# A change to a kernel

A Trainium2 kernel in raw Bass. Each change is traced through the code before it is run; then its result is given, and at the end why.

## The inputs

From the reference program:

~~~python
D_MODEL = 1024
BATCH = 1
SEQ = 256
DEPTH = 2
CHUNK = 64
Q_BLOCK = 128
NORM_EPS = 1e-6
RWKV_HEADS = 8
RWKV_HEAD_DIM = 64
RWKV_WIDTH = RWKV_HEADS * RWKV_HEAD_DIM
DECAY_LORA = 64
ICLR_LORA = 64
GATE_LORA = 128
DECAY_SCALE = math.exp(-0.5)
LNX_EPS = 64e-5
MLA_HEADS = 8
Q_LORA = 384
KV_LORA = 256
QK_NOPE = 64
QK_ROPE = 32
V_HEAD = 64
ROPE_THETA = 10000.0
D_FF = 2816
N_EXPERTS = 8
TOP_K = 2
D_FF_EXPERT = 3584
N_DENSE = (DEPTH + 1) // 2
N_MOE = DEPTH // 2
SHIFT_SIZES = (RWKV_WIDTH, RWKV_WIDTH, RWKV_WIDTH, DECAY_LORA, ICLR_LORA, GATE_LORA)
REST_SIZES = (Q_LORA, KV_LORA, QK_ROPE, D_MODEL, D_MODEL)
SHIFT_WIDTH = sum(SHIFT_SIZES)
IN_WIDTH = SHIFT_WIDTH + sum(REST_SIZES)
HEAD_DIM = 64
A_HEADS = 8
IDX_HEADS = 4
IDX_DIM = 64
TOPK_MAX = 256
B_HEADS = 4
B_VDIM = 2 * HEAD_DIM
D_A = A_HEADS * HEAD_DIM
D_B = B_HEADS * B_VDIM
FFN_HIDDEN = -(-8 * D_MODEL // (3 * 256)) * 256
EPS = 1e-6
DENSE_Q_BLOCK = 128
SPARSE_Q_BLOCK = 32
POS_OFFSET_MAX = 4096
def setup_inputs(seed=0):
    out = dict(first_inputs(seed))
    for name, value in second_inputs(seed + 1).items():
        if name != "x":
            out[name + "_2"] = value
    return out
def setup_inputs(seed=0):
    import zlib
    import numpy as np
    out = dict(_drawn_inputs(seed))
    spreads = {}
    factors = {'a0': 3.275,
     'k_k': 4.222,
     'lnx_g': 3.534,
     'lnx_b': 4.752,
     'q_norm': 7.506,
     'kv_norm': 3.501,
     'router_b': 3.096,
     'a_q_norm_2': 8.0,
     'a_k_norm_2': 8.0,
     'idx_k_norm_2': 3.684,
     'b_q_norm_2': 4.416,
     'b_k_norm_2': 4.991,
     'b_subln_2': 3.488}
    for name, (base, spread) in spreads.items():
        noise = np.random.default_rng([zlib.crc32(name.encode()), seed]).standard_normal(out[name].shape)
        drawn = base * np.exp(spread * noise) if base else spread * noise
        out[name] = __import__('jax').numpy.asarray(drawn.astype(out[name].dtype))
    for name, factor in factors.items():
        out[name] = (out[name] * factor).astype(out[name].dtype)
    return out
~~~

## The kernel

This version passes the check below. Parts that the changes do not touch are left out, as marked.

~~~python
import math
from contextlib import ExitStack
import numpy as np
import concourse.bass as bass
import concourse.mybir as mybir
F32 = mybir.dt.float32
I32 = mybir.dt.int32
ALU = mybir.AluOpType
ACT = mybir.ActivationFunctionType
AX = mybir.AxisListType
P = 128
T = 256
TT = T // P
D = 1024
KD = D // P
# ... lines 16 to 22 left out
SHIFT_M = 14
SHIFT_W = SHIFT_M * P
FF = 2816
FF_E = 3584
EXPERTS = 8
FW = 256
# ... lines 29 to 37 left out
STRIP = 32
# ... lines 39 to 47 left out
LATE = NS * STRIP - 3 * STRIP
FE = 512
CHUNKS_E = FF_E // FE
WIDE = 5
WAYS = 512
# ... lines 53 to 110 left out
    def put(name, a, rows=slice(0, P)):
        at, w = CONST[name]
# ... lines 113 to 154 left out
        self.n, self.pos, self.done, self.per = n, 0, [0] * n, 0
# ... lines 156 to 163 left out
        self.before, self.per = list(self.done), per
# ... lines 165 to 167 left out
        self.done = [b + trips * (d - b) for b, d in zip(self.before, self.done)]
def build(nc, A, out):
    ctx = ExitStack()
    with ctx:
        def sb(name, shape, dt=F32):
            return ctx.enter_context(nc.sbuf_tensor(name, shape, dt))
        def sem(name):
            return ctx.enter_context(nc.semaphore(name))
# ... lines 176 to 179 left out
        ones = sb("ones", [P, P])
# ... lines 181 to 183 left out
        sh = sb("sh", [P, SHIFT_M, T])
        qa = sb("qa", [P, 6, T])
        sg = sb("sg", [P, 16, T])
# ... lines 187 to 191 left out
        gain = sb("gain", [P, 8])
# ... lines 193 to 208 left out
        silu_ready = sem("silu_ready")
# ... lines 210 to 221 left out
        h_ready = sem("h_ready")
# ... lines 223 to 229 left out
        merged = sem("merged")
        mod_full, mod_summed, mod_copied = sem("mod_full"), sem("mod_summed"), sem("mod_copied")
        c_in, ident_in, cpad_zeroed = sem("c_in"), sem("ident_in"), sem("cpad_zeroed")
        out_stored = sem("out_stored")
        pos_in = sem("pos_in")
# ... lines 235 to 241 stand in the diff
        index_roped = sem("index_roped")
# ... lines 243 to 252 left out
        x_squared, squares_added = sem("x_squared"), sem("squares_added")
# ... lines 254 to 259 left out
        x_ready = sem("x_ready")
# ... lines 261 to 264 left out
        sent, heard, used_banks = {}, {}, {}
        def one(name):
            sent[name] = sent.get(name, 0) + 1
            return 1
        def counts_of(who):
# ... lines 270 to 272 left out
            def next_of(name, per=1):
                k = heard[who, name] = heard.get((who, name), 0) + per
                return k
            def read_out(key):
                b, k, per = used_banks[key]
                return drained[b], count(k + 1, per)
            def full(key):
                b, k, per = used_banks[key]
                return filled[b], count(k + 1, per)
            def stepped():
# ... lines 283 to 288 stand in the diff
            return drained[used_banks[key][0]]
# ... lines 290 to 296 left out
        def c(name, lo=0, hi=None):
            a, w = CONST[name]
            return con[:, a + lo:a + (w if hi is None else hi)]
        def over(ap, n):
            return ap.unsqueeze(1).to_broadcast([ap.shape[0], n, ap.shape[-1]])
        def each(ap, n):
            return ap.unsqueeze(2).to_broadcast([ap.shape[0], ap.shape[-1], n])
        ident, blk = c("ident"), c("blk")
# ... lines 305 to 308 left out
        def col2(l, name, j=0, n=1):
            i = l * V2_ROWS + V2[name] + j
            return pv[:, 2, i:i + n]
# ... lines 312 to 334 left out
        sq = h
# ... lines 336 to 346 left out
        FT = FF // P
        hidden = tiles(0, FT)
# ... lines 349 to 354 left out
        DOWN_PARTS = [(0, 4), (8, 4), (16, 3)]
        UP_UNITS, DOWN_UNITS = 2 * (FF // FW - 1), D // FW
        UNIT_PIECES = UP_UNITS + DOWN_UNITS * len(DOWN_PARTS)
# ... lines 358 to 399 left out
        qk, qkr = tiles(0, 20), tiles(5, 20)
# ... lines 401 to 407 left out
        pb2 = W4[:, 0:1536].rearrange("p (b n) -> p b n", b=4)
# ... lines 409 to 414 stand in the diff
        ahead, expert_of, taken, nth, keyed = (table(EXPERTS, EXPERTS) for _ in range(5))
# ... lines 416 to 435 left out
        def _(pe):
# ... lines 437 to 439 left out
            def mm(o, lhsT, rhs, start=True, stop=True, last=False, skip=False):
                ins = nc.tensor.matmul(o, lhsT, rhs, start=start, stop=stop, skip_group_check=skip)
                if wide_release and not last:
                    ins.then_inc(wide_used[wide_release.pop(0)], 1)
                elif release and not last:
                    ins.then_inc(ring_used[release.pop(0)], 1)
                return ins
            def take(key):
                b, k, per = used_banks[key] = banks.next()
                if k or per:
                    pe.wait_ge(drained[b], count(k, per))
                return bank[b], filled[b]
# ... lines 452 to 473 left out
            def piece(kc, n=None):
                s, k, per = slots.next()
                n = n or 2048 // kc
                pe.wait_ge(ring_loaded[s], count(k + 1, per) * 16)
                return s, (lambda k0, lo, hi: ring[:, s, k0 * n + lo:k0 * n + hi])
            def contract(o, kt, lhs, rhs):
                for k in range(kt):
                    ins = mm(o, lhs(k), rhs(k), k == 0, k == kt - 1, last=k == kt - 1)
                return ins
# ... lines 483 to 547 left out
            def keep_busy(n):
                key = ("warm", warm[0])
                warm[0] += 1
                t, f = take(key)
                for i in range(n):
                    ins = mm(t[:, 0:P], ident, con[:, 0:P], last=i in (0, n - 1))
                    if i == 0:
                        ins.then_inc(f, 1)
                ins.then_inc(reader_of(key), 1)
            def first_norm_sums(tag):
                place = []
                def pair(p):
                    if p == 0:
                        place.extend(take(tag + (0,)))
                    t, f = place
                    pe.wait_ge(x_squared, next_of("x_squared"))
                    for k in (2 * p, 2 * p + 1):
                        ins = mm(t[:, 0:T], ones[:, :], sq[:, k, :], k == 0, k == KD - 1, last=k == KD - 1)
                    if p == 3:
                        ins.then_inc(f, 1)
                return pair
            def zeroed_columns(key, take=take):
                t, f = take(key)
                mm(t[:, 0:TT], zeros, con[:, 0:TT], True, False, skip=True)
                return t, f
            def column_sums(t, k, src, by, final=False):
# ... lines 574 to 581 stand in the diff
                    ins = mm(t[:, a * P:(a + 1) * P], ncol[:, at + a:at + a + 1].to_broadcast([P, P]), ident, last=True)
                ins.then_inc(f, 1)
            def norm_sums(tag, take=take, single=False):
                def pair(p):
# ... lines 586 to 589 left out
                    if single:
                        pe.wait_ge(squares_added, next_of("squares_added"))
# ... lines 592 to 595 left out
                    else:
# ... lines 597 to 599 left out
                        pe.wait_ge(x_squared, next_of("x_squared", 3))
                        column_sums(t, 4, sq, one_)
                        column_sums(t, 5, sq, one_)
                        pe.wait_ge(x_squared, next_of("x_squared"))
                        column_sums(t, 6, sq, one_)
                        pe.wait_ge(x_squared, next_of("x_squared"))
                    column_sums(t, 7, sq, one_, True).then_inc(f, 1)
# ... lines 607 to 618 stand in the diff
                        column_sums(t1, k, sq, c("eps", 0, 1))
                        ins = column_sums(t1, k, sqg, ones[:, 0:1], k == 7)
                    ins.then_inc(f1, 1)
# ... lines 622 to 630 stand in the diff
            def project_tile(tag, kt, src, at, held):
# ... lines 632 to 636 left out
                contract(t[:, 0:T], kt, lambda k: w(k, m * P, m * P + P), lambda k: src[:, k, :]).then_inc(f, 1)
                if m == 16 // kt - 1:
                    release.append(s)
            def project(tag, kt, src, pair=None, parts=None, mods=0):
                def part(at, k):
                    if parts and at == 0:
                        pe.wait_ge(parts, next_of("merged"))
                    return src[:, k, :]
                n = 2048 // kt
                for q in range(D // n):
                    hand_mods(mods_ahead(q) if mods else 0)
                    s, w = piece(kt)
                    for m in range(n // P):
                        at = q * (n // P) + m
                        t, f = take(tag + (at,))
                        contract(t[:, 0:T], kt, lambda k: w(k, m * P, m * P + P), lambda k: part(at, k)).then_inc(f, 1)
                        if pair and at in (2, 4, 6):
                            pair(at // 2 - 1)
                    release.append(s)
                if pair:
                    pair(3)
            def ffn_up(key, first):
                s1, w1 = piece(8)
                s3, w3 = piece(8)
                for m in range(2):
                    t, f = take(key + (m,))
                    for half, w in ((0, w1), (1, w3)):
                        for k in range(KD):
                            moving = normed_h(k) if first and m == half == 0 else h[:, k, :]
                            ins = mm(t[:, half * T:half * T + T], w(k, m * P, m * P + P), moving,
                                     k == 0, k == KD - 1, last=(half == 1 and k == KD - 1))
                    ins.then_inc(f, 1)
                release.extend([s1, s3])
# ... lines 670 to 720 left out
            def hand_mods(n):
# ... lines 722 to 735 stand in the diff
                for n in range(UP_UNITS):
# ... lines 737 to 762 left out
            def combine(m, o):
                for j in range(NJ):
# ... lines 765 to 771 stand in the diff
                        ins = nc.tensor.transpose(t[:, i * P:(i + 1) * P], h[:, g * 4 + i, a * P:(a + 1) * P], ident)
# ... lines 773 to 857 left out
                for m in range(KD):
# ... lines 859 to 864 left out
                    else:
# ... lines 866 to 874 stand in the diff
            nc.tensor.transpose(t[:, 0:KD], c_rows, ident[0:KD, 0:KD]).then_inc(f, 1)
# ... lines 876 to 888 left out
            first = first_norm_sums(("n1", 0))
# ... lines 890 to 901 left out
            for l in range(2):
# ... lines 903 to 1160 left out
                else:
                    pe.wait_ge(router_in, next_of("router_in", 32))
                    t, f = take(("logit_parts",))
                    for k in range(KD):
# ... lines 1165 to 1172 stand in the diff
                    pe.wait_ge(squared, next_of("squared"))
                    sums(("hn", l, g), blk, n, sq2, take_beside)
# ... lines 1175 to 1181 left out
                def between(u):
                    if u == 5:
                        head_sums(0)
                    elif u == 9:
                        head_sums(1)
                    elif u == 11:
                        index_scores()
                    elif u == 13:
                        head_sums(2)
                    elif u == 18:
                        head_sums(3)
# ... lines 1193 to 1198 stand in the diff
                            held[:] = piece(8, 256)
                        s, w = held
                        t, f = take(("gt", l, m))
                        lo = m % 2 * P
                        contract(t[:, 0:T], KD, lambda k: w(k, lo, lo + P), lambda k: h[:, k, :]).then_inc(f, 1)
# ... lines 1204 to 1212 left out
                for _, n, kind in B2_PIECES:
# ... lines 1214 to 1216 left out
                    if kind == "nat":
                        for a in range(TT):
# ... lines 1219 to 1223 left out
                            between(u)
                            u += 1
                        nat += 1
# ... lines 1227 to 1234 stand in the diff
                        u += 1
                        for a in range(TT):
# ... lines 1237 to 1239 left out
                            if a:
# ... lines 1241 to 1251 stand in the diff
                            u += 1
# ... lines 1253 to 1259 left out
                attention(("A", l),
                          lambda u, a: qkr[side(u), u // 2, a * P:(a + 1) * P],
                          lambda u, n: qkr[side(u), 4 + u // 2, 0:n],
                          lambda hd, kt: avn[:, kt, hd * 64:hd * 64 + 64], side, take_beside, beside_a)
                pe.wait_ge(ysub, next_of("ysub"))
# ... lines 1265 to 1281 stand in the diff
            def fn(o, i, f, **kw):
                return nc.scalar.activation(o, i, f, **kw)
            def square_pair(p):
                fn(sq[:, 2 * p:2 * p + 2, :], x[:, 2 * p:2 * p + 2, :], ACT.Square).then_inc(x_squared, one("x_squared"))
# ... lines 1286 to 1376 left out
            def scale_mods(first, last):
                for n in range(first, last):
                    s, uses = mod_at_slot[n]
                    act.wait_ge(ring_loaded[s], uses * 16)
                    for k in range(KD):
# ... lines 1382 to 1391 stand in the diff
                for n in range(UP_UNITS + DOWN_UNITS):
# ... lines 1393 to 1398 stand in the diff
                        act.wait_ge(x_ready, next_of("x_ready"))
                        square_pair(n - UP_UNITS - 1)
                    act.wait_ge(*full(unit + ("a",)))
                    fn(to[:, 7, :], psum_of(unit + ("a",))[:, 0:P], ACT.Copy).then_inc(first_copied, one("first_copied"))
                    if mods:
                        ahead = n + 1 if n + 1 < UP_UNITS else UP_UNITS + len(DOWN_PARTS) * (n + 2 - UP_UNITS) - 1
                        scale_mods(scaled, mods_until(ahead + 2))
                        scaled = mods_until(ahead + 2)
# ... lines 1407 to 1636 left out
            for l in range(2):
                if l:
                    column_roots(("m1", l, 0), 0)
                def head_squares(i):
                    g, n = HN_GROUPS[i]
                    fn(sq2[:, 0:n, :], qk[:, g:g + n, :], ACT.Square).then_inc(squared, one("squared"))
                def head_roots(i):
                    g, n = HN_GROUPS[i]
                    if i:
                        act.wait_ge(headscaled, len(HN_GROUPS) * l + i)
# ... lines 1647 to 1653 stand in the diff
                    elif u == 8:
                        act.wait_ge(*read_out(("tr", l, 14)))
# ... lines 1656 to 1698 left out
                for _, n, kind in B2_PIECES:
# ... lines 1700 to 1709 left out
                    elif kind == "idx":
                        act.wait_ge(*full(("tr", l, 10)))
                        nc.scalar.activation(qk[:, 10, :], psum_of(("tr", l, 10))[:, 0:T], ACT.Copy
                                             ).then_inc(reader_of(("tr", l, 10)), 1)
                        between(u)
                        u += 1
                        for a in range(TT):
# ... lines 1717 to 1719 left out
                            between(u)
# ... lines 1721 to 1726 stand in the diff
                            between(u)
# ... lines 1728 to 1733 left out
                fn(sq2[:, :, :], oB2[:, :, :], ACT.Square).then_inc(squared, one("squared"))
# ... lines 1735 to 1752 stand in the diff
            gates = Turns(1)
            V = nc.vector
            def tt(o, a, b, op):
                return V.tensor_tensor(o, a, b, op)
            def ts(o, a, s1, s2=None, op0=ALU.mult, op1=ALU.add):
                return V.tensor_scalar(o, a, s1, s2, op0, op1) if s2 is not None else V.tensor_scalar(o, a, s1, None, op0)
# ... lines 1759 to 1769 left out
            def rows_of(key):
                rows = key[:-1] + ("rows",)
                dve.wait_ge(*full(rows))
                return psum_of(rows)[:, 0:T]
            def rows_read(key):
# ... lines 1775 to 1781 stand in the diff
                    inverse_columns(key)
# ... lines 1783 to 1790 stand in the diff
                    return
                dve.wait_ge(x_squared, next_of("x_squared", len(tiles) * (2 if p == 1 else 1)))
                for t in tiles:
                    ins = tt(t[:, 0:2, :], t[:, 0:2, :], t[:, 2 * p:2 * p + 2, :], ADD)
                if until == 1:
                    ins.then_inc(squares_added, one("squares_added"))
# ... lines 1797 to 1804 left out
                    next_of("x_squared", more * len(tiles))
# ... lines 1806 to 1829 left out
                def scaled(u):
                    b, st = u % 2, 12 + 2 * (u % 2)
                    dve.wait_ge(*full(tag + ("s", u)))
                    t = psum_of(tag + ("s", u))
                    stt(sm[:, b, :], t[:, 0:384], scale, mask, MUL, ADD).then_inc(reader_of(tag + ("s", u)), 1)
                    dve.wait_ge(*read_out(tag + ("s", u)))
                    V.tensor_reduce(small[:, st:st + 1], sm[:, b, 0:P], AX.X, ALU.max)
                    V.tensor_reduce(small[:, st + 1:st + 2], sm[:, b, P:3 * P], AX.X, ALU.max).then_inc(dve_step, 1)
                    dve.wait_ge(dve_step, stepped())
                    ts(small[:, st:st + 2], small[:, st:st + 2], -1.0).then_inc(scores_max, one("scores_max"))
# ... lines 1840 to 1903 left out
            def add_late(i):
# ... lines 1905 to 1910 left out
                for k in range(KD // 2):
                    scaled = w[:, (k + KD // 2) * T:(k + KD // 2 + 1) * T]
# ... lines 1913 to 1921 left out
            def add_half(n, width):
# ... lines 1923 to 1929 left out
                if width > 256:
                    ins.then_inc(dve_step, 1)
# ... lines 1932 to 1938 stand in the diff
                    half = KD // 2 if n < UP_UNITS else DOWN_PARTS[part][1]
# ... lines 1940 to 2004 left out
# ... lines 2005 to 2012 stand in the diff
                    more = n + 1 < UNIT_PIECES
                    part = mods_until(n + 2) - 1 if mods and mods_after(n + 2) else None
# ... lines 2015 to 2188 left out
            for l in range(2):
# ... lines 2190 to 2463 left out
                for ms in ((0, 1), (2, 3), (4, 5), (6,), (7,)) if l else ():
# ... lines 2465 to 2474 left out
                        dve.wait_ge(dve_step, stepped())
# ... lines 2476 to 2487 stand in the diff
                    by = rows_of(("m1", 0, 0))
# ... lines 2489 to 2495 stand in the diff
                    ins.then_inc(dve_step, 1)
                    rows_read(("nf", 0))
                    dve.wait_ge(dve_step, stepped())
                    dve.wait_ge(*read_out(("lam",)))
                    for b in range(2):
                        tt(small[:, 8 + b:9 + b], small[:, 5 + 2 * b:6 + 2 * b], small[:, 4 + 2 * b:5 + 2 * b], SUB).then_inc(dve_step, 1)
                        dve.wait_ge(dve_step, stepped())
                        ts(small[:, 8 + b:9 + b], small[:, 8 + b:9 + b], -LAM_INIT[b], op0=ADD).then_inc(dve_step, 1)
# ... lines 2504 to 2585 left out
                for m in range(KD):
# ... lines 2587 to 2590 left out
                    tt(tmp2[:, m % 4, :], t[:, 0:T], sg[:, m, :], MUL).then_inc(reader_of(("ua", l, m)), 1)
                    dve.wait_ge(*read_out(("ua", l, m)))
                    tt(mrg2[:, m, :], mrg2[:, m, :], tmp2[:, m % 4, :], ADD).then_inc(merged, one("merged"))
                for m in range(KD):
# ... lines 2595 to 2615 stand in the diff
            slots, wide_until = Turns(SLOTS), {}
            def load(src, kc, n):
                s, k, per = slots.next()
                if k or per:
                    sp_.wait_ge(ring_used[s], k + reg[0] * per if per else k)
                if s in wide_until:
                    sp_.wait_ge(wide_used[s // 2], wide_until.pop(s))
                sp_.dma_start(ring[:, s, 0:kc * n].rearrange("p (c n) -> p c n", c=kc), src).then_inc(ring_loaded[s], 16)
            def rows(w):
# ... lines 2625 to 2640 left out
            def fast_ffn(w1, w3, w2, mods=False):
                def begin_mods(piece_):
                    if mods and mods_after(piece_):
                        next_modulation(mods_after(piece_))
                for q in range(FF // FW):
                    for half, w in enumerate((w1, w3)):
                        load(rows(w)[:, :, q * FW:(q + 1) * FW], KD, FW)
                        begin_mods(2 * q + half)
                for g in range(DOWN_UNITS):
                    for j, (k0, half) in enumerate(DOWN_PARTS):
                        load(rows(w2)[:, k0:k0 + 2 * half, g * FW:(g + 1) * FW], 2 * half, FW)
                        begin_mods(2 + UP_UNITS + g * len(DOWN_PARTS) + j)
            for l in range(2):
# ... lines 2654 to 2677 left out
                else:
                    sp_.wait_ge(ids_ready, next_of("ids_ready"))
                    for n, (kind, i, k) in enumerate(PIECES):
# ... lines 2681 to 2690 left out
                        for r in range(EXPERTS):
                            if kind == "d":
                                row = i * FE + k // 2 * P
                                for to, col in ((n - 1) % WIDE, 0), (n % WIDE, WAYS):
                                    src = A["moe_w2"][0, bass.ds(expert[r], 1), row:row + P, col:col + WAYS]
                                    sp_.dma_start(wide[to][:, r * WAYS:(r + 1) * WAYS], src.rearrange("o p n -> p (o n)")
                                                  ).then_inc(wide_loaded[to], 16)
                            else:
                                to = n % WIDE
                                src = A["moe_w1" if kind == "g" else "moe_w3"][0, bass.ds(expert[r], 1), k * P:(k + 1) * P, i * FE:(i + 1) * FE]
# ... lines 2701 to 2704 left out
            for l in range(2):
# ... lines 2706 to 2708 left out
                matrix(A["w_up_a_2"][l], 4)
# ... lines 2710 to 2715 stand in the diff
                r = src.shape[0] if len(src.shape) == 2 else 1
# ... lines 2717 to 2777 left out
def kernel(**inputs):
# ... lines 2779 to 2784 left out
    for name in _INS + ["consts"]:
        a = constants() if name == "consts" else _np.ascontiguousarray(inputs[name])
        arrays[f"in_{name}_dram"] = a
        A[name] = nc.dram_tensor(f"in_{name}_dram", a.shape, _mybir.dt.from_np(a.dtype), kind="ExternalInput").ap()
# ... lines 2789 to 2792 left out
~~~

## The check

Each version is built for the chip and then run in the instruction-level simulator with its race detector on. The run must end, and the outputs must be finite and agree with the reference within bounds. A version can fail by a data race, a semaphore race, a deadlock, NaN or inf, wrong values, a read of memory that it has not written, or a refusal by the build. The simulator fills memory that was never written with NaN and refuses most reads of bytes that still belong to an earlier tile. The race detector takes semaphore waits and drains, with what follows from them, as order. Queue order serves between TensorE's matmuls and transposes, except in the row-tile case below; on another engine it does not order a compute instruction's write after an earlier compute instruction's read, whatever the distance. It also counts as data races, when nothing orders them, two engines on one PSUM bank and 32-partition quadrant, reads included; two matmuls from different row tiles of one tiling mode into one bank and quadrant; and two Pool instructions in which different Q7 cores both read or both write the same 16 partitions, the cores being counted from each operand's start partition. A wait on an engine's compute instruction covers its earlier compute instructions. Most reads of SBUF or PSUM bytes last written under another tensor's name are refused, padding included.

## Change 1, to the kernel above

~~~diff
--- before.py
+++ after.py
@@ -235,7 +235,8 @@
         powers_ready = sem("powers_ready")
         probs = sem("probs")
         qnormed = sem("qnormed")
-        scaled_h = sem("scaled_h")
+        scaled_h, scaled_x = sem("scaled_h"), sem("scaled_x")
+        last_copied = sem("last_copied")
         rooted = sem("rooted")
         inverted = sem("inverted")
         roped = sem("roped")
@@ -283,6 +284,8 @@
                 steps[0] += 1
                 return steps[0]
             return reg, count, next_of, read_out, full, stepped
+        def out_rows(first, a, n):
+            return h[:, 2 * a:2 * a + 2, :].rearrange("p j t -> p (j t)") if n == 4 else h[:, first + a, :]
         def psum_of(key):
             return area[used_banks[key][0]]
         def reader_of(key):
@@ -409,6 +412,7 @@
         oA2, oB2 = tiles(18, 4), tiles(19, 4)
         mrg2, tmp2 = tiles(12, 8), tiles(14, 4)
         xg, sqg = tiles(18, 8), sg[:, 0:8, :]
+        x_scaled, row_scale = sg[:, 8:16, :], sh[:, 12, :]
         picked, placed, unpicked = words(16), words(16), words(16)
         keys, ranks, ids, key_of, left, most, more, need = (words(8) for _ in range(8))
         upto, before, base, nth_at, nth_rank = (words(8) for _ in range(5))
@@ -574,8 +578,9 @@
                 for a in range(TT):
                     ins = mm(t[:, a:a + 1], src[:, k, a * P:(a + 1) * P], by, False, final, last=final, skip=True)
                 return ins
-            def norm_rows(key, at, take=take):
-                keep_busy(2)
+            def norm_rows(key, at, take=take, busy=2):
+                if busy:
+                    keep_busy(busy)
                 pe.wait_ge(inverted, next_of("inverted"))
                 t, f = take(key + ("rows",))
                 for a in range(TT):
@@ -607,12 +612,19 @@
                     norm_rows(tag, 2, take)
                     keep_busy(4 if tag[0] in ("n1", "n2") else 2)
                 return pair
+            def late_norm(key, take, sums):
+                def first():
+                    t, f = zeroed_columns(key + (0,), take)
+                    pe.wait_ge(squares_added, next_of("squares_added"))
+                    for k, squares in sums:
+                        if squares:
+                            pe.wait_ge(x_squared, next_of("x_squared", squares))
+                        ins = column_sums(t, k, sq, ones[:, 0:1], k == 7)
+                    ins.then_inc(f, 1)
+                return first, lambda: norm_rows(key, 2, take, 0)
             def two_norm_sums():
-                def pair(p):
-                    if p < 3:
-                        return
-                    (t0, f0), (t1, f1) = zeroed_columns(("nf", 0)), zeroed_columns(("m1", 0, 0))
-                    keep_busy(8)
+                def first():
+                    (t0, f0), (t1, f1) = [zeroed_columns(key, take_beside) for key in (("nf", 0), ("m1", 0, 0))]
                     pe.wait_ge(squares_added, next_of("squares_added"))
                     for k, squares in ((0, 6), (6, 2), (7, 2)):
                         pe.wait_ge(x_squared, next_of("x_squared", squares))
@@ -622,9 +634,7 @@
                     for k in (0, 6, 7):
                         ins = column_sums(t0, k, sq, ones[:, 0:1], k == 7)
                     ins.then_inc(f0, 1)
-                    norm_rows(("m1", 0), 2)
-                    norm_rows(("nf",), 6)
-                return pair
+                return first, lambda: norm_rows(("m1", 0), 2, take_beside, 0)
             def normed_h(k):
                 pe.wait_ge(h_ready, next_of("h_ready"))
                 return h[:, k, :]
@@ -722,14 +732,58 @@
                 for _ in range(n):
                     s, k, _ = slots.next()
                     mod_at_slot[len(mod_at_slot)] = s, k + 1
-            def fast_ffn(key, rows, pair, mods=False):
+            def first_hidden(key, norm):
+                s1, w1 = piece(8)
+                s3, w3 = piece(8)
+                for m in range(2):
+                    t, f = take(key + (m,))
+                    for half, w in ((0, w1), (1, w3)):
+                        for k in range(KD):
+                            if m == half == 0:
+                                pe.wait_ge(scaled_x, next_of("scaled_x"))
+                            ins = mm(t[:, half * T:half * T + T], w(k, m * P, m * P + P), x_scaled[:, k, :],
+                                     k == 0, k == KD - 1, last=(half == 1 and k == KD - 1))
+                        if m == 0:
+                            if half == 1:
+                                ins.then_inc(f, 1)
+                            norm[half]()
+                    if m:
+                        ins.then_inc(f, 1)
+                release.extend([s1, s3])
+                pe.wait_ge(h_ready, next_of("h_ready", KD))
+            def outs(first, n):
+                pe.wait_ge(x_ready, next_of("x_ready", 2 if n > 2 else 1 if first == 4 else 2))
+                if n == 4:
+                    for a in range(TT):
+                        t, f = take(("out", first, a))
+                        for i in range(4):
+                            ins = nc.tensor.transpose(t[:, i * P:(i + 1) * P], x[:, first + i, a * P:(a + 1) * P], ident)
+                        ins.then_inc(f, 1)
+                else:
+                    for a in range(TT):
+                        if first == 6 or a == 0:
+                            t, f = take(("out", first, a))
+                        at = a * T if first < 6 else 0
+                        for i in range(2):
+                            ins = nc.tensor.transpose(t[:, at + i * P:at + (i + 1) * P],
+                                                      x[:, first + i, a * P:(a + 1) * P], ident)
+                        if first == 6 or a:
+                            ins.then_inc(f, 1)
+            def fast_ffn(key, rows, pair, mods=False, norm=None, final=False):
                 def pass_mods(piece_):
                     hand_mods(mods_after(piece_) if mods else 0)
                 def behind(n):
                     pass_mods(n + 2)
                     if mods and n == UNIT_PIECES - 2:
                         folded_columns()
-                ffn_up(key + (0,), True)
+                    if final and n == UNIT_PIECES - 1 - len(DOWN_PARTS):
+                        outs(0, 4)
+                    elif final and n == UNIT_PIECES - 2:
+                        outs(4, 2)
+                if norm:
+                    first_hidden(key + (0,), norm)
+                else:
+                    ffn_up(key + (0,), True)
                 pass_mods(1)
                 pe.wait_ge(*read_out(rows))
                 summed = next_of("token_sums_ready", 1 + len(DOWN_PARTS)) - len(DOWN_PARTS)
@@ -765,7 +819,7 @@
                     ins = mm(o, y_of(j)[:, m * P:(m + 1) * P], pick_out[:, j, :], j == 0, j == NJ - 1,
                              last=j == NJ - 1, skip=True)
                 return ins
-            def experts(norm):
+            def experts():
                 def turned_tokens(a, g):
                     t, f = take(("hnat", a, g))
                     for i in range(4):
@@ -866,9 +920,6 @@
                         ins = combine(m, accum[:, m, :])
                         if m % 2 or m == KD - 2:
                             ins.then_inc(acc_full, one("acc_full"))
-                    if m in (3, 5, 7):
-                        norm(m // 2 - 1)
-                norm(3)
             pe.wait_ge(ident_in, next_of("ident_in", 16))
             pe.wait_ge(c_in, next_of("c_in", 16))
             t, f = take(("c",))
@@ -1165,8 +1216,9 @@
                         r = slice(STRIP * (k % 4), STRIP * (k % 4 + 1))
                         ins = mm(t[r, 0:T], rt[:, k * STRIP:(k + 1) * STRIP], normed_h(k), k < 4, k >= 4, last=True, skip=True)
                     ins.then_inc(f, 1)
-                    experts(two_norm_sums())
-                pe.wait_ge(x_ready, next_of("x_ready", 5))
+                    experts()
+                if l == 0:
+                    pe.wait_ge(x_ready, next_of("x_ready", 5))
             for l in range(2):
                 def head_sums(i):
                     g, n = HN_GROUPS[i]
@@ -1193,6 +1245,7 @@
                     elif u == 22:
                         head_sums(4)
                 nat, u, held = 0, 0, []
+                norm = late_norm(("m1", 1), take, [(0, 0), (1, 0), (4, 3), (5, 0), (6, 1), (7, 1)]) if l else two_norm_sums()
                 def gate_tiles(tag, hd):
                     for m in GATES_AT[tag][hd + 1]:
                         if m % 2 == 0:
@@ -1227,8 +1280,9 @@
                     elif kind == "idx":
                         t, f = take(("tr", l, 10))
                         for k in range(KD):
+                            hk = normed_h(k)
                             for half in range(2):
-                                ins = mm(t[64 * half:64 * half + 64, 0:T], w(k, 0, 64), h[:, k, :], k == 0, k == KD - 1,
+                                ins = mm(t[64 * half:64 * half + 64, 0:T], w(k, 0, 64), hk, k == 0, k == KD - 1,
                                          last=k == KD - 1, skip=True)
                         ins.then_inc(f, 1)
                         between(u)
@@ -1241,11 +1295,30 @@
                                 release.append(s)
                             between(u)
                             u += 1
+                    elif u == 0:
+                        for m in range(2):
+                            t, f = take(("tr", l, kind + m))
+                            for k in range(KD):
+                                if m == 0:
+                                    pe.wait_ge(scaled_x, next_of("scaled_x"))
+                                elif k == KD // 2:
+                                    norm[1]()
+                                ins = mm(t[:, 0:T], w(k, m * P, m * P + P), x_scaled[:, k, :], k == 0, k == KD - 1,
+                                         last=k == KD - 1)
+                            ins.then_inc(f, 1)
+                            if m == 0:
+                                norm[0]()
+                            else:
+                                release.append(s)
+                            between(u)
+                            u += 1
+                        if l == 0:
+                            norm_rows(("nf",), 6, take_beside, 0)
+                        pe.wait_ge(x_ready, next_of("x_ready", 5))
                     else:
                         for m in range(2):
                             t, f = take(("tr", l, kind + m))
-                            contract(t[:, 0:T], KD, lambda k: w(k, m * P, m * P + P),
-                                     lambda k: h[:, k, :] if u else normed_h(k)).then_inc(f, 1)
+                            contract(t[:, 0:T], KD, lambda k: w(k, m * P, m * P + P), lambda k: h[:, k, :]).then_inc(f, 1)
                             if m:
                                 release.append(s)
                             between(u)
@@ -1265,17 +1338,10 @@
                 project(("ub", l), 4, oB2)
                 pe.wait_ge(*read_out(("A", l, "o", 7)))
                 project(("ua", l), 4, oA2)
-                project(("wo2", l), 8, mrg2, norm_sums(("m2", l), take_beside, True), merged)
-                fast_ffn(("ffn2", l), ("m2", l, "rows"), norm_sums(("m1", 1)) if l == 0 else None)
-                if l == 0:
-                    pe.wait_ge(x_ready, next_of("x_ready", 5))
-            for g in range(2):
-                pe.wait_ge(x_ready, next_of("x_ready", 2))
-                for a in range(TT):
-                    t, f = take(("out", a, g))
-                    for i in range(4):
-                        ins = nc.tensor.transpose(t[:, i * P:(i + 1) * P], x[:, g * 4 + i, a * P:(a + 1) * P], ident)
-                    ins.then_inc(f, 1)
+                project(("wo2", l), 8, mrg2, None, merged)
+                fast_ffn(("ffn2", l), ("m2", l, "rows"), None, False,
+                         late_norm(("m2", l), take_beside, [(0, 0), (6, 4), (7, 1)]), l == 1)
+            outs(6, 2)
         @block.scalar
         def _(act):
             reg, count, next_of, read_out, full, stepped = counts_of("act")
@@ -1382,10 +1448,31 @@
                         w = ring[:, s, k * T:(k + 1) * T]
                         ins = fn(w, w, ACT.Copy, scale=cpad[:, k, 11:12])
                     ins.then_inc(part_scaled, 1)
-            def fast_ffn(key, squares, mods=False):
+            def store(first, a, n):
+                act.dma_start(out[0, a * P:(a + 1) * P, first * P:(first + n) * P], out_rows(first, a, n)).then_inc(out_stored, 16)
+            def outs(first, n):
+                if n == 4:
+                    for a in range(TT):
+                        act.wait_ge(*full(("out", first, a)))
+                        fn(out_rows(first, a, n), psum_of(("out", first, a))[:, 0:n * P], ACT.Copy
+                           ).then_inc(reader_of(("out", first, a)), 1)
+                        act.wait_ge(*read_out(("out", first, a)))
+                        store(first, a, n)
+                else:
+                    act.wait_ge(*full(("out", first, 0)))
+                    fn(h[:, first:first + 2, :].rearrange("p j t -> p (j t)"), psum_of(("out", first, 0)), ACT.Copy
+                       ).then_inc(reader_of(("out", first, 0)), 1)
+                    act.wait_ge(*read_out(("out", first, 0)))
+                    for a in range(TT):
+                        store(first, a, n)
+            def fast_ffn(key, squares, mods=False, norm=False, final=False):
                 for m in range(2):
-                    act.wait_ge(*full(key + (0, m)))
-                    fn(sh[:, m, :], psum_of(key + (0, m))[:, 0:T], ACT.Silu).then_inc(silu_ready, 1)
+                    if norm:
+                        act.wait_ge(*read_out(key + (0, m)))
+                        fn(sh[:, m, :], sh[:, 4 + 2 * m, :], ACT.Silu).then_inc(silu_ready, 1)
+                    else:
+                        act.wait_ge(*full(key + (0, m)))
+                        fn(sh[:, m, :], psum_of(key + (0, m))[:, 0:T], ACT.Silu).then_inc(silu_ready, 1)
                 scaled = mods_until(2)
                 if mods:
                     scale_mods(MODS_EARLY, scaled)
@@ -1393,6 +1480,9 @@
                     unit, to = key + ("unit", n), parts[n % 3]
                     if mods and n == UP_UNITS + DOWN_UNITS - 1:
                         copy_folded()
+                    if final and n == UP_UNITS + DOWN_UNITS - 1:
+                        outs(0, 4)
+                        outs(4, 2)
                     if squares and n > UP_UNITS:
                         if n == UP_UNITS + 1:
                             table_of_roots()
@@ -1647,7 +1737,8 @@
                     root_by_log([(("hn", l, g, j), min(2, n - 2 * j)) for j in range((n + 1) // 2)], rs2, 64, 0)
                 def between(u):
                     if u == 2:
-                        act.wait_ge(*read_out(("tr", l, 10)))
+                        for m in (8, 9, 10):
+                            act.wait_ge(*read_out(("tr", l, m)))
                         head_squares(0)
                     elif u == 5:
                         head_roots(0)
@@ -1721,6 +1812,10 @@
                             u += 1
                     else:
                         for m in range(2):
+                            if kind == 8:
+                                between(u)
+                                u += 1
+                                continue
                             act.wait_ge(*full(("tr", l, kind + m)))
                             nc.scalar.activation(qk[:, kind + m, :], psum_of(("tr", l, kind + m))[:, 0:T], ACT.Copy
                                                  ).then_inc(reader_of(("tr", l, kind + m)), 1)
@@ -1735,18 +1830,13 @@
                 attention(("A", l), beside_a)
                 projected_squares("wo2", l)
                 column_roots(("m2", l, 0), 0)
-                fast_ffn(("ffn2", l), l == 0)
-            next_of("x_ready", 4)
-            for g in range(2):
-                for a in range(TT):
-                    act.wait_ge(*full(("out", a, g)))
-                    nc.scalar.activation(h[:, 2 * (2 * a + g):2 * (2 * a + g) + 2, :].rearrange("p j t -> p (j t)"), psum_of(("out", a, g))[:, 0:512], ACT.Copy
-                                         ).then_inc(reader_of(("out", a, g)), 1)
-                    act.wait_ge(*read_out(("out", a, g)))
-                    act.dma_start(out[0, a * P:(a + 1) * P, g * 512:(g + 1) * 512],
-                                  h[:, 2 * (2 * a + g):2 * (2 * a + g) + 2, :].rearrange("p j t -> p (j t)")
-                                  ).then_inc(out_stored, 16)
-            act.wait_ge(out_stored, 64)
+                fast_ffn(("ffn2", l), l == 0, False, True, l == 1)
+            next_of("x_ready", 5)
+            act.wait_ge(*full(("out", 6, 0)))
+            fn(out_rows(6, 0, 2), psum_of(("out", 6, 0))[:, 0:T], ACT.Copy).then_inc(reader_of(("out", 6, 0)), 1)
+            act.wait_ge(*read_out(("out", 6, 0)))
+            store(6, 0, 2)
+            act.wait_ge(out_stored, 96)
         @block.vector
         def _(dve):
             reg, count, next_of, read_out, full, stepped = counts_of("dve")
@@ -1775,7 +1865,7 @@
                 rows = key[:-1] + ("rows",)
                 at = 8 if key[0] != "nf" else 10
                 V.tensor_copy(ncol[:, at:at + 1], psum_of(rows)[:, 0:1]).then_inc(reader_of(rows), 1)
-            def full_norm(key, dst, gains, done, name, first=False):
+            def full_norm(key, dst, gains, done, name, first=False, keep=False):
                 if first:
                     by = rs[:, 0, :]
                 else:
@@ -1783,8 +1873,16 @@
                     by = rows_of(key)
                 for j in range(KD):
                     stt(dst[:, j, :], x[:, j, :], gains[:, j:j + 1], by, MUL, MUL).then_inc(done, one(name))
-                if not first:
+                if keep:
+                    keep_rows(key)
+                elif not first:
                     rows_read(key)
+            def keep_rows(key):
+                rows = key[:-1] + ("rows",)
+                V.tensor_copy(row_scale, psum_of(rows)[:, 0:T]).then_inc(reader_of(rows), 1)
+                dve.wait_ge(*read_out(rows))
+            def scaled(m, src, gain):
+                ts(x_scaled[:, m, :], src, gain).then_inc(scaled_x, one("scaled_x"))
             def add_squares(p, both=False, more=1, until=2):
                 tiles = [sq, sqg] if both else [sq]
                 if p == 0 or p > until:
@@ -1932,7 +2030,7 @@
                     halved[0] = stepped()
                 else:
                     ins.then_inc(ring_used[s], 1)
-            def fast_ffn(key, add_to_x, mods=False):
+            def fast_ffn(key, add_to_x, mods=False, norm=False):
                 loaded = {}
                 def weights(n):
                     _, part, _ = unit_of_piece(n)
@@ -2005,8 +2103,16 @@
                 for m in range(2):
                     dve.wait_ge(*full(key + (0, m)))
                     _, k, _ = gates.next()
-                    dve.wait_ge(silu_ready, k + 1)
-                    tt(hidden[:, m, :], psum_of(key + (0, m))[:, T:2 * T], sh[:, m, :], MUL).then_inc(reader_of(key + (0, m)), 1)
+                    t = psum_of(key + (0, m))
+                    if norm:
+                        tt(sh[:, 4 + 2 * m:6 + 2 * m, :], t.rearrange("p (i t) -> p i t", t=T), over(row_scale, 2), MUL
+                           ).then_inc(reader_of(key + (0, m)), 1)
+                        dve.wait_ge(*read_out(key + (0, m)))
+                        dve.wait_ge(silu_ready, k + 1)
+                        tt(hidden[:, m, :], sh[:, 5 + 2 * m, :], sh[:, m, :], MUL)
+                    else:
+                        dve.wait_ge(silu_ready, k + 1)
+                        tt(hidden[:, m, :], t[:, T:2 * T], sh[:, m, :], MUL).then_inc(reader_of(key + (0, m)), 1)
                 before = None
                 for n in range(UNIT_PIECES):
                     u, _, final = unit_of_piece(n)
@@ -2476,12 +2582,20 @@
                     for m in ms:
                         ins = ts(xg[:, m, :], x[:, m, :], col1(0, "norm_final", m))
                     ins.then_inc(x_ready, one("x_ready"))
+                    dve.wait_ge(x_ready, sent["x_ready"])
+                    for m in ms:
+                        scaled(m, xg[:, m, :], col2(0, "attn_norm", m))
                     if ms[-1] in (5, 6):
                         add_squares(ms[-1] - 4, True, 2)
                 dve.wait_ge(x_ready, sent["x_ready"])
             for l in range(2):
+                def first_tiles():
+                    for m in (8, 9):
+                        dve.wait_ge(*full(("tr", l, m)))
+                        tt(qk[:, m, :], psum_of(("tr", l, m))[:, 0:T], row_scale, MUL).then_inc(reader_of(("tr", l, m)), 1)
                 if l:
-                    full_norm(("m1", l, 0), h, col2(l, "attn_norm", 0, 8), h_ready, "h_ready")
+                    full_norm(("m1", l, 0), h, col2(l, "attn_norm", 0, 8), h_ready, "h_ready", keep=True)
+                    first_tiles()
                 else:
                     inverse_columns(("m1", 0, 0))
                     inverse_columns(("nf", 0), 4)
@@ -2489,7 +2603,8 @@
                     for j in range(KD):
                         stt(h[:, j, :], xg[:, j, :], col2(0, "attn_norm", j), by, MUL, MUL
                             ).then_inc(h_ready, one("h_ready"))
-                    rows_read(("m1", 0, 0))
+                    keep_rows(("m1", 0, 0))
+                    first_tiles()
                     by = rows_of(("nf", 0))
                     for j in range(KD):
                         ins = tt(x[:, j, :], xg[:, j, :], by, MUL)
@@ -2595,21 +2710,29 @@
                     dve.wait_ge(*full(("wo2", l, m)))
                     t = psum_of(("wo2", l, m))
                     tt(x[:, m, :], t[:, 0:T], x[:, m, :], ADD).then_inc(reader_of(("wo2", l, m)), 1)
+                    dve.wait_ge(*read_out(("wo2", l, m)))
+                    scaled(m, x[:, m, :], col2(l, "ffn_norm", m))
                     if m in (4, 6):
                         add_squares(m // 2 - 1, more=2)
                 dve.wait_ge(*read_out(("wo2", l, 7)))
-                full_norm(("m2", l, 0), h, col2(l, "ffn_norm", 0, 8), h_ready, "h_ready")
+                full_norm(("m2", l, 0), h, col2(l, "ffn_norm", 0, 8), h_ready, "h_ready", keep=True)
                 dve.wait_ge(h_ready, sent["h_ready"])
                 def add_to_x(g, quarters):
-                    for lo, n in ((0, 1), (1, 1)) if (l, g) == (0, 3) else ((0, 2),):
+                    for lo, n in ((0, 1), (1, 1)) if g == 3 else ((0, 2),):
                         m = 2 * g + lo
                         new = quarters[:, 2 * lo:2 * lo + 2 * n, :].rearrange("p i t -> p (i t)")
                         old = x[:, m:m + n, :].rearrange("p j t -> p (j t)")
                         tt(old, old, new, ADD).then_inc(x_ready, one("x_ready"))
+                    if l == 0:
+                        dve.wait_ge(x_ready, sent["x_ready"])
+                        for m in (2 * g, 2 * g + 1):
+                            scaled(m, x[:, m, :], col2(1, "attn_norm", m))
                     if (l, g) == (0, 2):
                         add_squares(1, until=1)
-                fast_ffn(("ffn2", l), add_to_x)
+                fast_ffn(("ffn2", l), add_to_x, False, True)
                 dve.wait_ge(x_ready, sent["x_ready"])
+            dve.wait_ge(*full(("out", 6, 1)))
+            V.tensor_copy(out_rows(6, 1, 2), psum_of(("out", 6, 1))[:, 0:T]).then_inc(last_copied, 1)
         @block.sync
         def _(sp_):
             reg, count, next_of, read_out, full, stepped = counts_of("sp")
@@ -2710,6 +2833,8 @@
                 matrix(A["w_out_2"][l], 8)
                 w = A["w_ffn_in_2"][l]
                 fast_ffn(w[:, 0:FF], w[:, FF:2 * FF], A["w_ffn_out_2"][l])
+            sp_.wait_ge(last_copied, 1)
+            sp_.dma_start(out[0, P:T, 6 * P:8 * P], out_rows(6, 1, 2)).then_inc(out_stored, 16)
         @block.gpsimd
         def _(pool):
             def vector_in(v, row, src, n=P, col=0):
~~~

### Trace

1. The hunks in order.
 - Semaphores `scaled_x` and `last_copied` are new.
 - `out_rows` maps output blocks onto `h`.
 - `x_scaled` = `sg[:, 8:16, :]`, `row_scale` = `sh[:, 12, :]`.
 - PE: `norm_rows` gains `busy`. `late_norm` is new. `two_norm_sums` returns two functions and uses `take_beside`.
 - PE: `first_hidden` and `outs` are new; `fast_ffn` gains `norm` and `final`. The expert loop loses `norm`, and the `x_ready` wait becomes l == 0 only.
 - PE: the `u == 0` tiles read `x_scaled`, and `idx` waits `h_ready`.
 - ACT: early output stores; silu from `sh[:, 4 + 2m]`; tiles 8 and 9 are skipped; the final wait is 96.
 - DVE: `keep_rows`, `scaled`, `first_tiles`, scaled first hidden tiles, a split of g == 3 in both layers, and a last copy.
 - SP: the last store.

2. `scaled_x` counts. PE takes one per k at `u == 0` and one per k in `first_hidden`, for two layers: 4 × 8 = 32. DVE gives 8 in the `ms` loop (2+2+2+1+1), 8 in `wo2` of layer 0, 2 per g in `add_to_x` when `l == 0` (8), and 8 in `wo2` of layer 1. That is 32, in the order in which PE consumes them. The count agrees.

3. `x_ready` on PE. The `ms` loop gives 5; the wait that became l == 0 only is replaced by `next_of("x_ready", 5)` after the first tiles of layer 0. The layer 0 FFN gives 5 (g = 0, 1, 2, then two for g = 3), taken at layer 1's `u == 0`. Layer 1 gives 5 again, and `outs` takes 2, 1 and 2. The first covers x tiles 0–3, the second 4–5, the third 6–7. Each read of `x` waits for its own writer.

4. `x_squared` on PE. The `m1` list of layer 1 sums to 3+1+1 = 5, the same as the old 3, 1, 1 branch, with tiles 0 and 1 after `squares_added` (`until=1`). The `m2` list is 4+1 = 5; DVE's own bookkeeping for that norm is 2 + 1 + `more=2` = 5. The pair keeps 6+2+2 = 10 for two squared tensors. No drift of the counter.

5. Does `first_hidden` deadlock? PE runs half 0 for k = 0..7, then the column sums, then half 1, then `norm_rows`, which waits `inverted`. ACT's roots need only the column bank; DVE's `inverse_columns` needs only ACT. DVE then takes the rows, writes `h` eight times and keeps the rows before it waits `full(key + (0, 0))`, which PE has already incremented at half 1. PE's `h_ready` wait of 8 follows tile m = 1, and DVE's eight writes do not depend on it. It advances.

6. Same question at `u == 0`. PE completes tile 8, does column sums, and at k = 4 of tile 9 waits for the inverse. DVE reaches `first_tiles` after the rows, which precede the rest of tile 9. In layer 0 `nf` rows come after tile 9, and DVE asks for them after `first_tiles`. `inverted` is raised for `m1` first and `nf` second, matching. ACT skips both tiles when `kind == 8`, calling `between` for each; at `u == 2` it waits for `read_out` of 8, 9 and 10 before squaring. `idx` at u = 2 takes the eight `h_ready` counts formerly taken at `u == 0`.

7. Are the side banks still holding expert sums when `zeroed_columns(key, take_beside)` writes them? The bank map is not printed. PE issues it after eight `scaled_x` waits, and those DVE increments follow the DVE formation of every x and xg tile. An access to the expert results that feeds x is therefore complete either way.

8. `x_scaled` writes. In `wo2`, earlier readers of the upper half of `sg` are the gates merged by DVE; `read_out(("ua", l, m))` and then `read_out(("wo2", l, m))` are waited before `scaled`. In `add_to_x`, the reader was PE's `first_hidden`; DVE waited on that bank's `full`. Later gate writes follow gate matmuls, which PE issues after its `x_scaled` reads. The RAW from `x` is closed by the read_out or `x_ready` wait just before. Ordered.

9. `row_scale` is written by `keep_rows` and followed by `dve.wait_ge(*read_out(rows))`. Could `sh[:, 4:8]` or `sh[:, 12]` be part of the FFN's `parts`? The lines that place `parts` are left out. The printed users of `sh` in that phase are tiles 0, 1, 4–7 and 12, which are disjoint.

10. The scaled hidden tiles. DVE writes `sh` 4–5 (m = 0) and 6–7 (m = 1) with the drain increment; ACT waits on it, writes silu into `sh[:, m]`, and DVE waits both before the product. The product into `hidden[:, m]` now has no increment. Does PE read it unordered? Hidden tiles are read by the down pieces, after all further up units, which are also fed by DVE. A wait on an engine's compute instruction covers its earlier compute instructions, so a wait for a later DVE result covers tiles 0 and 1. The exact waits are in left-out lines; the printed order shows no earlier reader. `t.rearrange` reads 512 floats, one 2 KiB bank; VectorE takes one PSUM input here and the other operand from SBUF, which the Trainium skill allows.

11. Releases. Removing the `keep_busy` matmuls removes places that pop `release` and `wide_release`. After the expert weights, `combine` still issues NJ−1 non-last matmuls per m, so the wide slots are freed before the next `piece`. `norm_rows` uses `last=True` and carries only `f`; no instruction gets two increments.

12. Early outputs. `behind` at UNIT_PIECES−4 (last piece of g = 2) waits for x of g = 0 and 1; at UNIT_PIECES−2 for g = 2. ACT reaches `outs` before its last unit copy and waits for both sets. Does x of g = 2 need ACT's last unit? The existing square pair waits for the same g = 2 `x_ready` at the same ACT point in layer 0, so it does not. Blocks go to `h` 0–1, 2–3, 4–5, 6 and 7, disjoint; `h` was last read by up matmuls that PE issued before the transposes. The Trainium skill states that matmuls complete in program order, so `full` covers those reads.

13. Tail. Stores: two for tiles 0–3, two for 4–5, one for (6, 0), one by SP: 6 × 16 = 96, the new wait. SP waits `last_copied` before reading `h[:, 7, :]`. Banks of (6, 0) and (6, 1) are two takes, so ACT and DVE read different banks. The a = 0 and a = 1 halves for tiles 4–5 occupy columns 0–255 and 256–511, and land as `h[:, 4]` and `h[:, 5]`.

14. Values: column scaling by `by` commutes with the contraction over features, so scaling after the matmul equals normalising before; silu takes the already scaled operand. Gains match the `h` versions.

15. Weighing: no fault was found on the printed lines. The riskiest new access is the unsignalled `hidden[:, m, :]` write of step 10, closed by later DVE increments through in-order coverage; the unprinted placement of `parts` remains. A pass is forecast.

Verdict before the run: it passes the check (chance of passing: 73 in 100).

### Result

The version passed the check. It also gave the right result on a Trainium2 chip.

## Why change 1 passed

A near version failed with a semaphore race:

~~~text
SemaphoreRace: Activation (I-16391) waits for semaphore $177 last_copied >= 1, which can be met by Activation (I-16389) (incremented it to 1) and also by DVE (I-21865) (incremented it to 2): on hardware the wait may pass after either.
~~~

From that version to this one:

~~~diff
--- before.py
+++ after.py
@@ -1834,6 +1834,6 @@
             next_of("x_ready", 5)
             act.wait_ge(*full(("out", 6, 0)))
-            fn(out_rows(6, 0, 2), psum_of(("out", 6, 0))[:, 0:T], ACT.Copy).then_inc(last_copied, 1)
-            act.wait_ge(last_copied, 1)
+            fn(out_rows(6, 0, 2), psum_of(("out", 6, 0))[:, 0:T], ACT.Copy).then_inc(reader_of(("out", 6, 0)), 1)
+            act.wait_ge(*read_out(("out", 6, 0)))
             store(6, 0, 2)
             act.wait_ge(out_stored, 96)
@@ -2834,5 +2834,5 @@
                 w = A["w_ffn_in_2"][l]
                 fast_ffn(w[:, 0:FF], w[:, FF:2 * FF], A["w_ffn_out_2"][l])
-            sp_.wait_ge(last_copied, 2)
+            sp_.wait_ge(last_copied, 1)
             sp_.dma_start(out[0, P:T, 6 * P:8 * P], out_rows(6, 1, 2)).then_inc(out_stored, 16)
         @block.gpsimd
~~~

The place that could most easily break is the tail, where two engines finish the last output block. ACT copies `out_rows(6, 0, 2)` and DVE copies `out_rows(6, 1, 2)`.

In this version ACT's copy raises `reader_of(("out", 6, 0))` and ACT waits `act.wait_ge(*read_out(("out", 6, 0)))`. Only DVE's `V.tensor_copy(out_rows(6, 1, 2), ...).then_inc(last_copied, 1)` raises `last_copied`, so `sp_.wait_ge(last_copied, 1)` has one possible increment.

The near version let both copies raise `last_copied`, while ACT waited for 1. The message names that: the wait of I-16391 can be met by ACT's own I-16389 or by DVE's I-21865. Had DVE come first, ACT could have stored rows that its own copy had not finished writing. The wait for 2 on SP was sound as a count; ACT's wait for 1 was the ambiguous one.

The rule, from the check and the message: an increment that a wait does not count, and that could meet the wait in place of one that it counts, must be ordered after the wait or after the increments that the wait counts. The code settles the case by having the two copies raise different semaphores. `act.wait_ge(out_stored, 96)` takes all six stores, 6 × 16, so SP's store needs no order against ACT's.

The trace in hindsight. The forecast was right. Step 13 decided it: it counts six stores to 96 and pairs SP's wait with `last_copied`, though it does not say that DVE's copy is that semaphore's only increment.

Step 3 holds on a recount: `outs` takes 2, 1 and 2, and 2 + 1 + 2 = 5, the five `x_ready` increments of layer 1.

Step 15 named the unsignalled `hidden[:, m, :]` write as the riskiest new access. That write is indeed unsignalled and the run accepted it; the fault of the near version lay elsewhere, at the tail copies.

Step 7 argued around an unprinted bank map, and steps 9 and 10 rested on left-out lines for `parts` and the down pieces. The pass settles those doubts for the checker, and the chip run gave the right result.

To carry over. When a change splits a last copy between two engines, check that each increment which a wait on the copies' semaphore does not count is ordered after that wait or after the increments that it counts, and that each store waits for the copy of its own rows.
